# A change to a kernel

A Trainium2 kernel in raw Bass. Each change is traced through the code before it is run; then its result is given, and at the end why.

## The inputs

From the reference program:

~~~python
D_MODEL = 2048
BATCH = 1
SEQ = 256
DEPTH = 2
N_MIXERS = 2
N_LAYERS_A = (DEPTH + 1) // 2
N_LAYERS_B = DEPTH // 2
DSA_PATTERNS = ((128, 1), (512, 4), (2048, 16))
DSA_GROUPS = len(DSA_PATTERNS)
DSA_HEADS = 16
DSA_HEAD_DIM = 128
DSA_WIDTH = DSA_HEADS * DSA_HEAD_DIM
DSA_BLOCK = 128
DSA_IN = 3 * DSA_GROUPS * DSA_WIDTH + DSA_WIDTH
MLA_HEADS = 16
MLA_Q_RANK = 512
MLA_KV_RANK = 512
MLA_NOPE = 128
MLA_ROPE = 64
MLA_V = 128
MLA_WIDTH = MLA_HEADS * MLA_V
MLA_IN = MLA_Q_RANK + MLA_KV_RANK + MLA_ROPE + MLA_WIDTH
MLA_QBLOCK = 128
ROPE_THETA = 10000.0
RMS_EPS = 1e-6
LN_EPS = 1e-5
DEEPNORM_ALPHA = (2 * DEPTH) ** 0.25
DEEPNORM_BETA = (8 * DEPTH) ** -0.25
CHUNK = 64
EPS = 1e-6
NEG = -1e30
CONV_K = 4
HD_A = 128
W_A = D_MODEL // 2
H_A = W_A // HD_A
LOOKBACK = 8
BAND = (LOOKBACK + 1) * CHUNK
REL_MAX = 256
H_B = 4
W_B = D_MODEL // 2
HD_B = W_B // H_B
FORGET_BIAS = 3.0
W_C = D_MODEL // 2
N_BLK_C = 8
BLK_C = W_C // N_BLK_C
C_RG = 8.0
HD_D = 128
def setup_inputs(seed=0):
    out = dict(first_inputs(seed))
    for name, value in second_inputs(seed + 1).items():
        if name != "x":
            out[name + "_2"] = value
    return out
def setup_inputs(seed=0):
    import zlib
    import numpy as np
    out = dict(_drawn_inputs(seed))
    spreads = {}
    factors = {'mla_q_norm': 8.0,
     'mla_kv_norm': 8.0,
     'ev_qn_gain_2': 8.0,
     'ev_kn_gain_2': 8.0,
     'ev_rel_bias_2': 4.734,
     'od_conv_c_b_2': 4.293,
     'od_gate_b_2': 6.961,
     'od_onorm_2': 3.558}
    for name, (base, spread) in spreads.items():
        noise = np.random.default_rng([zlib.crc32(name.encode()), seed]).standard_normal(out[name].shape)
        drawn = base * np.exp(spread * noise) if base else spread * noise
        out[name] = jnp.asarray(drawn.astype(out[name].dtype))
    for name, factor in factors.items():
        out[name] = (out[name] * factor).astype(out[name].dtype)
    return out
~~~

## The kernel

This version passes the check below. Parts that the changes do not touch are left out, as marked.

~~~python
from contextlib import ExitStack
import math
import numpy as np
import concourse.bass as bass
import concourse.mybir as mybir
F32 = mybir.dt.float32
F32R = mybir.dt.float32r
I32 = mybir.dt.int32
ALU = mybir.AluOpType
ACT = mybir.ActivationFunctionType
AX = mybir.AxisListType
P = 128
D = 2048
S = 256
TB = S // P
KT = D // P
N = 512
# ... lines 18 to 20 left out
DEPTH = 2
ALPHA = (2 * DEPTH) ** 0.25
LN_EPS = 1e-5
EPS = 1e-6
THETA = 10000.0
# ... lines 26 to 31 stand in the diff
LAST_UNITS = ((0, 0), (0, 1), (0, 2), (1, 0), (1, 1), (1, 2), (0, 3), (1, 3))
EARLY = (6, 4, 6, 6)
# ... lines 34 to 42 left out
    def up(self, name):
        assert self.names[self.n % len(self.names)] == name, (name, self.names[self.n % len(self.names)])
        self.n += 1
        return self.sem, 1
    def at(self, turn, name):
        return self.sem, turn * len(self.names) + self.place[name] + 1
# ... lines 49 to 103 left out
def bc(ap, dim, n):
    u = ap.unsqueeze(dim)
    shape = list(u.shape)
    shape[dim] = n
    return u.broadcast_to(shape)
def row(v, n):
    return bass.AP(v.tensor, v.offset, [[0, P], [1, n]])
def flat(v):
    return v.rearrange("p a b -> p (a b)")
def build_program(nc, a, out, layers=(0, 1, 2, 3)):
    assert tuple(layers) == (0, 1, 2, 3)
    ctx = ExitStack()
    with ctx:
        def sb(name, shape, dt=F32):
            return ctx.enter_context(nc.sbuf_tensor(name, shape, dt))
        def marks(name, names):
            return Marks(ctx.enter_context(nc.semaphore(name)), names)
# ... lines 121 to 123 left out
        whi = sb("whi", [P, 4, 2, N], F32R)
        wlo = sb("wlo", [P, 4, 2, N], F32R)
        xx = sb("xx", [P, 2, KT, S], F32R)
        xh, xl = xx[:, 0], xx[:, 1]
        x = sb("x", [P, TB, D])
        y = sb("y", [P, TB, D])
        ident = sb("ident", [P, P])
        ones = sb("ones", [P, P])
        nhalf = sb("nhalf", [P, 64])
        small = sb("small", [P, 256])
        stats = sb("stats", [P, TB, 4, 6])
        mv = sb("mv", [P, TB, 2])
        rstd = sb("rstd", [P, TB])
        hrstd = sb("hrstd", [P, TB])
        vec = sb("vec", [P, 256])
# ... lines 139 to 142 left out
        ps = ctx.enter_context(nc.psum_tensor("ps", [P, 8, N], F32))
# ... lines 144 to 156 left out
        hi_done, lo_done, half_done = sem("hi_done"), sem("lo_done"), sem("half_done")
        x_in = [sem(f"x_in{q}") for q in range(4)]
        rows_in = [sem(f"rows_in{q}") for q in range(4)]
        first_in = [sem(f"first_in{h}") for h in range(4)]
        x_out = [sem(f"x_out{q}") for q in range(5)]
        vec_in, tab_in = sem("vec_in"), [sem("pos_in"), sem("inv_in")]
# ... lines 163 to 169 stand in the diff
        m0_g = marks("m0_g", "iota zero first0 first1 band0 band1 same1 same2")
        m0_d = marks("m0_d", "bits0 low0 high0 bits1 low1 high1")
# ... lines 172 to 180 stand in the diff
        hd_a = marks("hd_a", "exp pt")
# ... lines 182 to 257 left out
        class L2:
            HA, W, HB, DB = 8, 1024, 4, 256
            c = Carve()
            bias, braw = c(8, 3 * P), c(8, 3 * P)
# ... lines 262 to 307 left out
        class L3:
# ... lines 309 to 326 left out
            rlow = flat(lane[1].E)[:, S:2 * S]
            rg, rone = flat(lane[1].E)[:, 0:S], flat(lane[1].TRN)[:, 0:S]
            w, w_out = a["od_w_in_2"][0], a["od_w_out_2"][0]
        LNC = Carve(WORK - 2 * D)
# ... lines 331 to 336 stand in the diff
                ("lam", a["od_lambda_2"][0].rearrange("(c p) -> c p", p=P), 8),
                ("ev", a["ev_norm_2"][0].rearrange("(c p) -> c p", p=P), 16),
                ("od", a["od_norm_2"][0].rearrange("(c p) -> c p", p=P), 16),
# ... lines 340 to 353 stand in the diff
        def x_there(layer, g):
            if layer == 0:
                return x_in[g // 2], 16 * TB
            return ln_d.at(layer - 1, f"x{g}") if layer < 3 else add_d.at(2, f"add{(0, 1, 2, 4)[g // 2]}")
# ... lines 358 to 372 left out
        def by_heads(w, p, n):
            places = [(e * P, e * n, P) for e in range(2)] + [(S + e * (n - P), e * n + P, n - P) for e in range(2)]
# ... lines 375 to 409 left out
        def out_bank(s):
            return 2 * (s % 2)
# ... lines 412 to 455 left out
        nothing = iter(())
# ... lines 457 to 460 left out
        def sync(sp):
            first = [half_ for _, halves in list(weights())[0:2] for half_ in halves]
            for q in range(4):
# ... lines 464 to 466 left out
                dst, src = first[q]
# ... lines 468 to 498 left out
        def tensor(pe):
            half = [0]
            def unit(side, k0, n, bank, start, stop, fine=False, then=None):
                for s in range(2):
                    h = half[0]
                    pe.wait_ge(lo_done, h + 1)
                    for l in range(2):
                        k = k0 + 2 * s + l
                        hi, lo = whi[:, h % 4, l, 0:n], wlo[:, h % 4, l, 0:n]
                        for tb in range(TB):
# ... lines 509 to 512 left out
                            if l == 1 and tb == TB - 1:
                                m.then_inc(half_done, 1)
# ... lines 515 to 521 left out
                    if not fine:
                        next(side, None)
            def block_by_rows(side, bank, wait_x):
                for u in range(2):
# ... lines 526 to 532 stand in the diff
                            k = 8 * u + 4 * s + t
                            for c in range(2):
                                cols = slice(c * P, (c + 1) * P)
# ... lines 536 to 544 left out
                        m.then_inc(half_done, 1)
                        half[0] += 1
                        next(side, None)
            def few_columns(side, n, bank, layer=None, between=None):
                for s in range(2):
                    h = half[0]
                    pe.wait_ge(lo_done, h + 1)
                    both_, hi = few_both(h, n), few_high(h, n)
# ... lines 553 to 559 stand in the diff
                        if k == 0:
                            m = pe.matmul(ps[0:n, bank, 0:S], hi[:, t], xl[:, k, :], start=False, stop=False)
                        if t == 7:
                            m.then_inc(half_done, 1)
# ... lines 564 to 568 left out
            def project(side, n, bank, fine=False, then=None):
                for j in range(4):
                    unit(side, 4 * j, n, bank, j == 0, j == 3, fine, then and then(j))
# ... lines 572 to 575 left out
            def keep_warm(n, bank):
                for _ in range(n):
                    pe.matmul(ps[:, bank, 0:P], ident[:, :], ident[:, :], start=True, stop=True)
            def turn_x(layer, groups=range(8)):
                for g in groups:
# ... lines 581 to 606 stand in the diff
                        turn_x(layer, (g + 2,))
            def turning_x(layer):
                def then(j):
                    return (lambda: turn_x(layer, (2 * j, 2 * j + 1))) if j < 3 else None
                return then
# ... lines 612 to 617 left out
            def turning_y(layer, ready):
                def then(j):
                    def turn():
                        for i in (2 * j, 2 * j + 1):
                            if i < EARLY[layer]:
                                if i >= 2:
                                    pe.wait_ge(*yt_d.at(8 * layer + i - 2, "lo"))
                                turn_y(layer, i, *ready[i])
                    return turn
                return then
            def last_unit(k0, bank):
                for tb in range(TB):
                    for s in range(2):
                        h = half[0] + s
                        pe.wait_ge(lo_done, h + 1)
                        for l in range(2):
                            k = k0 + 2 * s + l
                            hi, lo = whi[:, h % 4, l], wlo[:, h % 4, l]
                            o = ps[:, bank + tb, :]
                            pe.matmul(o, xh[:, k, tokens[tb]], hi, start=False, stop=False)
                            pe.matmul(o, xh[:, k, tokens[tb]], lo, start=False, stop=False)
                            m = pe.matmul(o, xl[:, k, tokens[tb]], hi, start=False, stop=s + l == 2)
                        if tb:
                            m.then_inc(half_done, 1)
# ... lines 642 to 647 stand in the diff
                        turn_y(layer, i, *rest)
# ... lines 649 to 652 left out
                pe.wait_ge(*yt_d.at(8 * layer + EARLY[layer] - 1, "lo"))
                for u, (s, m) in enumerate(LAST_UNITS):
                    if u < 3 or u == 6:
                        pe.wait_ge(*yt_d.at(8 * layer + 2 * m + 1, "lo"))
                    if (u, s) in ((0, 0), (3, 1)):
                        pe.wait_ge(*free[s])
                    unit(side, 4 * QUARTERS[layer][m], N, out_bank(s), m == 0, m == 3, fine, {0: more, 4: late}.get(u))
                for s in range(2):
                    pe.wait_ge(*add_d.at(layer, f"add{s}"))
# ... lines 662 to 670 stand in the diff
                scores().then_inc(*hd_p.up("sc"))
                yield from turns(gap)
                pe.wait_ge(*hd_a.at(h, "exp"))
                turned().then_inc(*hd_p.up("tp"))
# ... lines 675 to 681 left out
            def tables():
# ... lines 683 to 685 left out
                pe.transpose(ps[:, 7, P:2 * P], vrows[:, 1, :], ident[:, :]).then_inc(*setup_p.up("vec"))
# ... lines 687 to 695 left out
            def heads0(pair):
                yield
                for hh in range(2):
# ... lines 699 to 705 left out
                    def turned():
                        for b in range(8):
                            m = pe.transpose(flat4[:, b * P:(b + 1) * P], L0.sm[:, b // 4, b % 4 * P:(b % 4 + 1) * P], ident[:, :])
                        return m
# ... lines 710 to 746 left out
            def unit_of_heads(side, kind):
                for s in range(2):
                    h = half[0]
                    pe.wait_ge(lo_done, h + 1)
                    for l in range(2):
                        k = 4 * kind + 2 * s + l
                        first, last = s + l == 0, s + l == 2
                        for g in range(2 if kind else 3):
                            o = ps[:, 2 * kind + g // 2, g % 2 * S:(g % 2 + 1) * S]
                            hi, lo = whi[:, h % 4, l, g * P:(g + 1) * P], wlo[:, h % 4, l, g * P:(g + 1) * P]
# ... lines 757 to 783 left out
                    def turned():
                        for b in range(3):
                            m = pe.transpose(ps[:, Q + 1, b * P:(b + 1) * P], L1.sm[:, b * P:(b + 1) * P], ident[:, :])
                        return m
# ... lines 788 to 856 left out
                    def turned():
                        for b in range(3):
                            m = pe.transpose(ps[:, Q + 1, b * P:(b + 1) * P], L2.sm[:, b * P:(b + 1) * P], ident[:, :])
                        return m
# ... lines 861 to 1054 left out
            def delta_gates():
# ... lines 1056 to 1058 left out
                pe.transpose(ps[:, Q + 1, 16:32], L3.rdec[0:16, P:S], ident[0:16, 0:16]).then_inc(*dg_p.up("cols"))
                yield from turns(16)
                pe.wait_ge(*dg_d.at(0, "gg"))
                pe.transpose(ps[0:8, Q + 2, 0:P], L3.gg[:, 0], ident[:, :])
                pe.transpose(ps[0:8, Q + 2, P:S], L3.gg[:, 1], ident[:, :]).then_inc(*dg_p.up("rg"))
                yield from turns(8)
                pe.wait_ge(*dg_d.at(0, "dec1"))
# ... lines 1066 to 1072 stand in the diff
                    qk3_a.at(2, "qk"), v3_a.at(1, "v"), qk3_a.at(3, "qk"), z3_d.at(0, "z"), z3_d.at(1, "z")]
            for n in range(12):
                pe.wait_ge(*free[n])
                project(side, N, 2 * (n % 2), fine=True,
                        then=turning_y(3, [[z3_d.at(2, "mul")], [], [], [], [], []]) if n == 11 else None)
            last_product(3, side, [yt_d.at(29, "lo"), z3_d.at(3, "z")], [], [z3_d.at(3, "mul")], fine=True)
        def scalar(act):
            half = [0]
            def split(h):
                if h >= 2 * len(widths):
                    return
                u = h // 2
                if h < 4:
                    act.wait_ge(first_in[h], 16)
                else:
                    act.wait_ge(raw_in[u % 4], loaded[u + 4])
                if h >= 4:
                    act.wait_ge(half_done, h - 3)
                n = widths[u]
                act.copy(whi[:, h % 4, :, 0:n] if n > FEW else few_high(h, n),
                         whole_half(raw[:, u % 4, 2 * (h % 2):2 * (h % 2) + 2], n)).then_inc(hi_done, 1)
# ... lines 1094 to 1103 left out
            def unit(side, fine=False, then=None):
                for s in range(2):
                    for step in range(3 if fine else 1):
                        if step == (1 if fine else 0):
                            split(half[0] + AHEAD)
                        next(side, None)
                    half[0] += 1
                    if fine:
                        next(side, None)
                    if s == 1 and then is not None:
                        then()
                    if not fine:
                        next(side, None)
            def few_columns(side, between=None):
                for s in range(2):
# ... lines 1119 to 1122 left out
                    if s == 0 and between is not None:
                        between()
            def project(side, fine=False, then=None):
                for j in range(4):
# ... lines 1127 to 1133 stand in the diff
                        for l in range(2):
                            k = 2 * g + l
                            m = act.activation(xh[:, k, :], ps[:, 4 + g % 4, l * S:(l + 1) * S], ACT.Copy,
                                               scale=vcol(GAINS[layer], 1, k))
                    m.then_inc(*xt_a.up("hi"))
            def turning_x(layer):
                def then(j):
                    return (lambda: turn_x(layer, (2 * j, 2 * j + 1))) if j < 3 else None
                return then
            def turn_y(layer, i):
                place, bank = y_place(layer, i)
                act.wait_ge(*yt_p.at(8 * layer + i, "t"))
                act.copy(in_order(layer, xh, place), turned_back(layer, bank)).then_inc(*yt_a.up("hi"))
# ... lines 1147 to 1154 left out
            def last_product(layer, side, fine=False):
# ... lines 1156 to 1161 left out
                        turn_y(layer, i)
# ... lines 1163 to 1187 stand in the diff
                for tb, w in enumerate(parts):
                    m = act.activation(w, w, ACT.Exp, bias=nb[:, tb:tb + 1], scale=scale, accum_out=den[:, tb:tb + 1])
# ... lines 1190 to 1198 left out
            def gate(turn, src, c, scratch, half_scale=None):
                if half_scale is None:
                    act.activation(y[:, :, c], src, ACT.Copy, scale=0.5).then_inc(*g1_a.up("half"))
                    if turn:
                        act.wait_ge(*g1_d.at(turn - 1, "gate"))
                    act.activation(scratch, src, ACT.Tanh, scale=0.5).then_inc(*g1_a.up("tanh"))
# ... lines 1205 to 1212 left out
            def scaled(dst, src):
                for tb in range(TB):
                    m = act.activation(dst(tb), src(tb), ACT.Copy, scale=rstd[:, tb:tb + 1])
                return m
# ... lines 1217 to 1223 stand in the diff
                        m.then_inc(*rms_a.up("sq"))
# ... lines 1225 to 1630 left out
        def vector(dve):
            half = [0]
            def split(h):
                if h >= 2 * len(widths):
                    return
                dve.wait_ge(hi_done, h + 1)
                n = widths[h // 2]
                hi = whi[:, h % 4, :, 0:n] if n > FEW else few_high(h, n)
                dve.tensor_tensor(wlo[:, h % 4, :, 0:n] if n > FEW else few_low(h, n),
                                  whole_half(raw[:, h // 2 % 4, 2 * (h % 2):2 * (h % 2) + 2], n),
                                  hi.bitcast(F32), ALU.subtract).then_inc(lo_done, 1)
# ... lines 1642 to 1650 left out
            def unit(side, fine=False, then=None):
                for s in range(2):
                    for step in range(3 if fine else 1):
                        if step == (2 if fine else 0):
                            split(half[0] + AHEAD)
                        next(side, None)
                    half[0] += 1
                    if fine:
                        next(side, None)
                    if s == 1 and then is not None:
                        then()
                    if not fine:
                        next(side, None)
# ... lines 1664 to 1671 left out
            def project(side, fine=False, then=None):
                for j in range(4):
# ... lines 1674 to 1680 stand in the diff
                    else:
                        for l in range(2):
                            k = 2 * g + l
                            m = dve.scalar_tensor_tensor(out=xl[:, k, :], in0=ps[:, 4 + g % 4, l * S:(l + 1) * S],
                                                         scalar=vcol(GAINS[layer], 1, k), in1=xh[:, k, :].bitcast(F32),
                                                         op0=ALU.mult, op1=ALU.subtract)
                    m.then_inc(*xt_d.up("lo"))
            def turning_x(layer):
                def then(j):
                    return (lambda: turn_x(layer, (2 * j, 2 * j + 1))) if j < 3 else None
                return then
            def turn_y(layer, i):
                place, bank = y_place(layer, i)
                dve.wait_ge(*yt_a.at(8 * layer + i, "hi"))
                dve.tensor_tensor(in_order(layer, xl, place), turned_back(layer, bank),
                                  in_order(layer, xh, place).bitcast(F32), ALU.subtract).then_inc(*yt_d.up("lo"))
# ... lines 1697 to 1704 left out
            def last_product(layer, side, alpha, fine=False):
# ... lines 1706 to 1712 left out
                def add(q):
                    b = out_bank(q)
                    c = slice(q * N, (q + 1) * N)
# ... lines 1716 to 1721 stand in the diff
                        dve.wait_ge(*add_d.at(layer, f"add{q}"))
                        for tb in range(TB):
# ... lines 1724 to 1805 stand in the diff
                if h:
# ... lines 1807 to 1811 left out
                dve.tensor_scalar(nb, mx, -scale, None, ALU.mult).then_inc(*hd_d.up("nb"))
# ... lines 1813 to 1825 left out
            def squares(layer):
                yield from turns(6)
                dve.wait_ge(*rms_a.at(layer - 2, "sq"))
                dve.tensor_scalar(rstd[:, :], small[:, 0:2], 1.0 / D, EPS, ALU.mult, ALU.add).then_inc(*rms_d.up("mean"))
                dve.wait_ge(*rms_g.at(layer - 2, "pow"))
                dve.tensor_scalar(hrstd[:, :], rstd[:, :], 0.5, None, ALU.mult).then_inc(*rms_d.up("half"))
# ... lines 1832 to 1844 left out
                dve.tensor_scalar(L0.kk, L0.ang, 1 / two_pi, magic, ALU.mult, ALU.add).then_inc(*rope_d.up("k0"))
# ... lines 1846 to 1864 left out
            def masks(i, dil):
                dve.wait_ge(*(m0_d.at(0, "high0") if i else m0_g.at(0, "zero")))
# ... lines 1867 to 1871 left out
            def tables():
# ... lines 1873 to 1881 left out
                cosines()
# ... lines 1883 to 1888 stand in the diff
                    dve.wait_ge(*s0_d.at(pair, f"sum{n}"))
# ... lines 1890 to 2062 left out
                dve.tensor_tensor(L2.gif, L2.gif, bc(L2.ifb, 1, TB), ALU.add).then_inc(*mg_d.up("bias"))
# ... lines 2064 to 2203 left out
            def delta(pair):
# ... lines 2205 to 2208 left out
                KINDS = (("q", v.QT), ("k", v.KT), ("v", v.VT))
# ... lines 2210 to 2351 left out
                dve.tensor_scalar(L3.hgb, vcol("gb", 16), 0.5, None, ALU.mult).then_inc(*c3_d.up("gb"))
# ... lines 2353 to 2388 left out
        def gpsimd(pool):
# ... lines 2390 to 2399 left out
            pool.memset(L0.mask, 0.0).then_inc(*m0_g.up("zero"))
            pool.wait_ge(*m0_g.at(0, "zero"))
# ... lines 2402 to 2416 left out
            for pair in range(8):
                for n in range(6):
# ... lines 2419 to 2423 left out
                    pool.tensor_tensor(L0.t1, L0.h[:, n], bc(L0.cosa, 1, 2), ALU.mult).then_inc(*p0_g.up(f"cos{n}"))
            def layer_norm(layer, last_head):
# ... lines 2426 to 2433 stand in the diff
            pool.memset(L1.kpt[0], 0.0)
            pool.memset(L1.kpt[1], 0.0).then_inc(*m1_g.up("pad"))
            pool.wait_ge(*m1_g.at(0, "zero"))
# ... lines 2437 to 2439 left out
            pool.tensor_tensor(small[:, 4:8], small[:, 4:8], nhalf[:, 0:4], ALU.pow).then_inc(*la_g.up("pow"))
            for quad in range(4):
                pool.wait_ge(*e1_a.at(quad, "out2"))
                pool.wait_ge(*(p1_d.at(quad - 1, "r") if quad else la_d.at(0, "k")))
                pool.tensor_tensor(L1.t1, L1.qr, bc(L1.cost, 1, 2), ALU.mult).then_inc(*p1_g.up("cos"))
            layer_norm(1, 31)
            pool.wait_ge(*ln_d.at(1, "x7"))
# ... lines 2447 to 2450 left out
            pool.memset(L2.maskt, 0.0).then_inc(*c2_g.up("zero"))
            pool.wait_ge(*c2_g.at(0, "zero"))
# ... lines 2453 to 2461 left out
            pool.tensor_tensor(rstd[:, :], rstd[:, :], nhalf[:, 0:TB], ALU.pow).then_inc(*rms_g.up("pow"))
            for pair in range(4):
                pool.wait_ge(*p2_d.at(pair, "mean"))
                pool.tensor_tensor(small[:, 56:64], small[:, 56:64], nhalf[:, 0:8], ALU.pow).then_inc(*p2_g.up("pow"))
# ... lines 2466 to 2484 left out
            pool.tensor_tensor(rstd[:, :], rstd[:, :], nhalf[:, 0:TB], ALU.pow).then_inc(*rms_g.up("pow"))
# ... lines 2486 to 2503 left out
                pool.tensor_tensor(sc[:, 0:8], sc[:, 0:8], nhalf[:, 0:8], ALU.pow).then_inc(*dg.up("pow"))
# ... lines 2505 to 2547 left out
~~~

## The check

Each version is built for the chip and then run in the instruction-level simulator with its race detector on. The run must end, and the outputs must be finite and agree with the reference within bounds. A version can fail by a data race, a semaphore race, a deadlock, NaN or inf, wrong values, a read of memory that it has not written, or a refusal by the build. The simulator fills memory that was never written with NaN and refuses most reads of bytes that still belong to an earlier tile.

## Change 1, to the kernel above

~~~diff
--- before.py
+++ after.py
@@ -26,6 +26,7 @@
 Q = 4
 AHEAD = 3
 FEW = 64
+PARTS = 3
 IN_ORDER = tuple(range(KT // 2))
 ORDERS = (IN_ORDER, (4, 5, 6, 7, 0, 1, 2, 3), IN_ORDER, IN_ORDER)
 QUARTERS = ((0, 1, 2, 3), (2, 3, 0, 1), (0, 1, 2, 3), (0, 1, 2, 3))
@@ -163,7 +164,7 @@
         ln_in, l2_in, l3_in = [sem("lng_in"), sem("lnb_in")], [sem("relb_in"), sem("ifb_in")], \
             [sem("gw_in"), sem("alog_in"), sem("dtb_in"), sem("onorm_in")]
         const = marks("const", "zero ident ones nhalf")
-        setup_d = marks("setup_d", "zero vec")
+        setup_d = marks("setup_d", "zero vec gain bias")
         setup_p = marks("setup_p", "vec")
         rope_d = marks("rope_d", "pos ang*2 k0 k1 r*3 lim rc gt sub end")
         rope_a, rope_p = marks("rope_a", "raw tab"), marks("rope_p", "tab")
@@ -172,9 +173,10 @@
         xt_p, xt_a, xt_d = marks("xt_p", "t"), marks("xt_a", "hi"), marks("xt_d", "lo")
         yt_p, yt_a, yt_d = marks("yt_p", "t"), marks("yt_a", "hi"), marks("yt_d", "lo")
         add_d, out_p = marks("add_d", "add*5"), marks("out_p", "half")
-        st_d = marks("st_d", "stats aggr var h")
-        ln_g, ln_a, ln_d = marks("ln_g", "pow"), marks("ln_a", "q*3"), \
-            marks("ln_d", "g0 x0 g1 x1 g2 x2 g3 x3 g4 x4 g5 x5 g6 x6 g7 x7")
+        st_d = marks("st_d", "stats0 aggr0 var0 h0 stats1 aggr1 var1 h1")
+        xt_t = marks("xt_t", "f")
+        ln_g, ln_a, ln_d = marks("ln_g", "pow0 pow1 gain bias"), marks("ln_a", "n00 n10 n20 n01 n11 n21 q*3"), \
+            marks("ln_d", "g3 x3 g4 x4 g5 x5 g6 x6 g7 x7")
         rms_a, rms_g, rms_d = marks("rms_a", "sq"), marks("rms_g", "pow"), marks("rms_d", "mean half")
         hd_p = marks("hd_p", "sc tp pv")
         hd_d = marks("hd_d", "mx nb rden fin")
@@ -331,6 +333,8 @@
         ln_gain, ln_bias = LNC(D), LNC(D)
         vrows = y[:, 0, 0:2 * P].rearrange("p (g c) -> p g c", g=2)
         rows = [("cd", a["od_conv_d_w_2"][0].rearrange("j (c p) -> (j c) p", p=P), 96),
+                *((f"{kind}{layer}", a[f"ln_{kind}"][layer - 1][0:PARTS * S].rearrange("(c p) -> c p", p=P), 2 * PARTS)
+                  for layer in (1, 2) for kind in "gb"),
                 ("cw", a["od_conv_c_w_2"][0].rearrange("j (c p) -> (j c) p", p=P), 32),
                 ("cb", a["od_conv_c_b_2"][0].rearrange("(c p) -> c p", p=P), 8),
                 ("gb", a["od_gate_b_2"][0].rearrange("(c p) -> c p", p=P), 16),
@@ -340,14 +344,29 @@
                 ("qn", a["ev_qn_gain_2"], 1), ("kn", a["ev_kn_gain_2"], 1),
                 ("mq", a["mla_q_norm"][0].rearrange("(c p) -> c p", p=P), 4),
                 ("mk", a["mla_kv_norm"][0].rearrange("(c p) -> c p", p=P), 4)]
+        FIRST_ROWS = 96 + 8 * PARTS
         places, at = {}, 0
         for name, _, n in rows:
-            places[name] = P * (at >= 96) + at - 96 * (at >= 96)
+            places[name] = P * (at >= FIRST_ROWS) + at - FIRST_ROWS * (at >= FIRST_ROWS)
             at += n
         VEC_IN = 16 * len(rows)
         def vcol(name, n, k=0):
             return vec[:, places[name] + k:places[name] + k + n]
         GAINS = {2: "ev", 3: "od"}
+        def part_gain(layer, k):
+            return vcol("g1", 1, k) if layer == 1 else small[:, 96 + k:97 + k]
+        def part_bias(layer, k):
+            return vcol("b1", 1, k) if layer == 1 else small[:, 104 + k:105 + k]
+        def xt_turn(layer, g, tb=None):
+            if layer in (1, 2):
+                return (8, 19)[layer - 1] + (g + PARTS if tb is None else PARTS * tb + g)
+            return g if layer == 0 else 30 + g
+        def exact(g, tb):
+            o = (PARTS * tb + g) * S
+            return y[:, 0, o:o + S].rearrange("p (l t) -> p l t", l=2)
+        def part_of_bank(g, tb, l):
+            o = tb * S + l * P
+            return ps[:, 4 + g, o:o + P]
         tokens = [slice(tb * P, (tb + 1) * P) for tb in range(TB)]
         def head_scales(h):
             return [small[:, 16 + 8 * (h % 4) + 2 * i:18 + 8 * (h % 4) + 2 * i] for i in range(4)]
@@ -526,7 +545,7 @@
                     for s in range(2):
                         h = half[0]
                         if wait_x:
-                            pe.wait_ge(*xt_d.at(2 * h + 1, "lo"))
+                            pe.wait_ge(*xt_d.at(xt_turn(0, 2 * h + 1), "lo"))
                         pe.wait_ge(lo_done, h + 1)
                         hi, lo = block_half(whi[:, h % 4]), block_half(wlo[:, h % 4])
                         for t in range(4):
@@ -553,7 +572,7 @@
                     for t in range(8):
                         k = 8 * s + t
                         if layer is not None and k % 2 == 0:
-                            pe.wait_ge(*xt_d.at(8 * layer + k // 2, "lo"))
+                            pe.wait_ge(*xt_d.at(xt_turn(layer, k // 2), "lo"))
                         if k:
                             pe.matmul(ps[0:n, bank, 0:S], hi[:, t], xl[:, k, :], start=False, stop=False)
                         m = pe.matmul(ps[0:low_at(n) + n, bank, 0:S], both_[:, t], xh[:, k, :], start=k == 0, stop=k == KT - 1)
@@ -581,26 +600,51 @@
                     if layer in (1, 2) or g % 2 == 0:
                         pe.wait_ge(*x_there(layer, g))
                     if g >= 4:
-                        pe.wait_ge(*xt_d.at(8 * layer + g - 4, "lo"))
+                        if layer in (1, 2) and g - 4 < PARTS:
+                            pe.wait_ge(*xt_d.at(xt_turn(layer, g - 4, 1), "lo"))
+                        else:
+                            pe.wait_ge(*xt_d.at(xt_turn(layer, g - 4), "lo"))
                     four(4 + g % 4, lambda l, tb: x[:, tb, (2 * g + l) * P:(2 * g + l + 1) * P]).then_inc(*xt_p.up("t"))
+            def turn_part(layer, g, tb):
+                pe.wait_ge(*ln_a.at(layer - 1, f"n{g}{tb}"))
+                for l in range(2):
+                    k = 2 * g + l
+                    m = pe.transpose(part_of_bank(g, tb, l), x[:, tb, k * P:(k + 1) * P], ident[:, :])
+                m.then_inc(*xt_p.up("t"))
             def first_slab(layer):
-                keep_warm(14, 7)
-                turn_x(layer, (0,))
-                keep_warm(6, 7)
-                for g in range(8):
+                def three(h, g, l, tb):
+                    k = 2 * g + l
+                    o, hi, lo = ps[:, tb, :], whi[:, h % 4, l], wlo[:, h % 4, l]
+                    pe.matmul(o, xh[:, k, tokens[tb]], hi, start=k == 0, stop=False)
+                    pe.matmul(o, xh[:, k, tokens[tb]], lo, start=False, stop=False)
+                    return pe.matmul(o, xl[:, k, tokens[tb]], hi, start=False, stop=k == KT - 1)
+                for g in range(PARTS):
+                    h = half[0] + g
+                    pe.wait_ge(*xt_d.at(xt_turn(layer, g, 0), "lo"))
+                    pe.wait_ge(lo_done, h + 1)
+                    three(h, g, 0, 0)
+                    if g == 2:
+                        turn_part(layer, 0, 1)
+                    three(h, g, 1, 0)
+                    if g == 0:
+                        turn_part(layer, 2, 0)
+                turn_part(layer, 1, 1)
+                for g in range(PARTS):
+                    pe.wait_ge(*xt_d.at(xt_turn(layer, g, 1), "lo"))
+                    three(half[0], g, 0, 1)
+                    three(half[0], g, 1, 1).then_inc(half_done, 1)
+                    half[0] += 1
+                    if g == 0:
+                        turn_part(layer, 2, 1)
+                    else:
+                        turn_x(layer, (g + 2,))
+                for g in range(PARTS, 8):
                     h = half[0]
-                    pe.wait_ge(*xt_d.at(8 * layer + g, "lo"))
+                    pe.wait_ge(*xt_d.at(xt_turn(layer, g), "lo"))
                     pe.wait_ge(lo_done, h + 1)
                     for l in range(2):
-                        k = 2 * g + l
-                        hi, lo = whi[:, h % 4, l], wlo[:, h % 4, l]
                         for tb in range(TB):
-                            o = ps[:, tb, :]
-                            pe.matmul(o, xh[:, k, tokens[tb]], hi, start=k == 0, stop=False)
-                            pe.matmul(o, xh[:, k, tokens[tb]], lo, start=False, stop=False)
-                            m = pe.matmul(o, xl[:, k, tokens[tb]], hi, start=False, stop=k == KT - 1)
-                        if k == 0:
-                            turn_x(layer, (1,))
+                            m = three(h, g, l, tb)
                     m.then_inc(half_done, 1)
                     half[0] += 1
                     if g < 6:
@@ -642,6 +686,25 @@
                     if tb == 0:
                         m.then_inc(*out_p.up("half"))
                 half[0] += 2
+            def last_units(k0, bank, layer):
+                for tb in range(TB):
+                    for s in range(4):
+                        h = half[0] + s
+                        pe.wait_ge(lo_done, h + 1)
+                        for l in range(2):
+                            k = k0 + 2 * s + l
+                            hi, lo = whi[:, h % 4, l], wlo[:, h % 4, l]
+                            o = ps[:, bank + tb, :]
+                            pe.matmul(o, xh[:, k, tokens[tb]], hi, start=False, stop=False)
+                            pe.matmul(o, xh[:, k, tokens[tb]], lo, start=False, stop=False)
+                            m = pe.matmul(o, xl[:, k, tokens[tb]], hi, start=False, stop=k == KT - 1)
+                            if tb and l == 0 and s >= 2:
+                                turn_part(layer + 1, s - 2, 0)
+                        if tb:
+                            m.then_inc(half_done, 1)
+                    if tb == 0:
+                        m.then_inc(*out_p.up("half"))
+                half[0] += 4
             def last_product(layer, side, free, rest, ended, fine=False):
                 def more():
                     for i in range(EARLY[layer], 6):
@@ -662,9 +725,12 @@
                     if layer == 2 or s == 0:
                         project(nothing, N, out_bank(s), fine=fine, then=turning_x(3) if s else None)
                         continue
-                    for j in range(3):
+                    for j in range(3 if layer == 3 else 2):
                         unit(nothing, 4 * j, N, out_bank(s), j == 0, False, fine)
-                    last_unit(12, out_bank(s))
+                    if layer == 3:
+                        last_unit(12, out_bank(s))
+                    else:
+                        last_units(8, out_bank(s), layer)
             def attend(h, scores, turned, pv, gap, last):
                 if h:
                     pe.wait_ge(*hd_a.at(h - 1, "pt"))
@@ -1066,7 +1132,7 @@
                 pe.transpose(ps[:, Q + 2, 0:8], L3.rdec[0:8, 0:P], ident[0:8, 0:8])
                 pe.transpose(ps[:, Q + 2, 8:16], L3.rdec[0:8, P:S], ident[0:8, 0:8]).then_inc(*dg_p.up("dcol"))
                 yield
-            pe.wait_ge(*xt_d.at(8 * 3 + 4, "lo"))
+            pe.wait_ge(*xt_d.at(xt_turn(3, 4), "lo"))
             few_columns(nothing, 16, Q, 3, between=lambda: turn_x(3, (6, 7)))
             side = lanes(delta_gates, delta, lru, lambda n: nothing)
             free = [add_d.at(2, "add2"), add_d.at(2, "add4"), x3_a.at(0, "x"), x3_a.at(1, "x"), qk3_a.at(0, "qk"), v3_a.at(0, "v"), qk3_a.at(1, "qk"),
@@ -1127,7 +1193,7 @@
                     unit(side, fine, then and then(j))
             def turn_x(layer, groups=range(8)):
                 for g in groups:
-                    act.wait_ge(*xt_p.at(8 * layer + g, "t"))
+                    act.wait_ge(*xt_p.at(xt_turn(layer, g), "t"))
                     if layer < 2:
                         m = act.copy(xh[:, 2 * g:2 * g + 2, :], ps[:, 4 + g % 4, :].rearrange("p (l t) -> p l t", l=2))
                     else:
@@ -1163,25 +1229,57 @@
                 for u in range(8):
                     unit(side, fine, {0: more, 4: late}.get(u))
                 for s in range(2):
-                    project(nothing, fine, turning_x(3) if layer == 2 and s else None)
+                    if layer >= 2 or s == 0:
+                        project(nothing, fine, turning_x(3) if layer == 2 and s else None)
+                        continue
+                    for j in range(2):
+                        unit(nothing, fine)
+                    split(half[0] + AHEAD)
+                    half[0] += 4
             def first_slab(layer):
-                def normalise(q, tb):
-                    v = x[:, tb, q * N:(q + 1) * N]
+                def normalised(tb, c):
+                    v = x[:, tb, c]
                     return act.activation(v, v, ACT.Identity, bias=hrstd[:, tb:tb + 1], scale=rstd[:, tb:tb + 1])
-                act.wait_ge(*st_d.at(layer - 1, "h"))
-                normalise(1, 0)
-                turn_x(layer, (0,))
-                normalise(1, 1).then_inc(*ln_a.up("q0"))
-                normalise(2, 0)
-                normalise(2, 1).then_inc(*ln_a.up("q1"))
-                normalise(3, 0)
-                turn_x(layer, (1,))
-                normalise(3, 1).then_inc(*ln_a.up("q2"))
+                def part(g, tb):
+                    normalised(tb, slice(g * S, (g + 1) * S)).then_inc(*ln_a.up(f"n{g}{tb}"))
+                def quarter(q):
+                    for tb in range(TB):
+                        m = normalised(tb, slice(max(q * N, PARTS * S), (q + 1) * N))
+                    m.then_inc(*ln_a.up(f"q{q - 1}"))
+                def turned(g, tb):
+                    act.wait_ge(*xt_p.at(xt_turn(layer, g, tb), "t"))
+                    for l in range(2):
+                        k = 2 * g + l
+                        m = act.activation(xh[:, k, tokens[tb]], part_of_bank(g, tb, l), ACT.Identity,
+                                           bias=part_bias(layer, k), scale=part_gain(layer, k))
+                    m.then_inc(*xt_a.up("hi"))
+                split(half[0])
+                act.wait_ge(*st_d.at(layer - 1, "h0"))
+                act.wait_ge(*setup_d.at(0, "bias"))
+                part(0, 0)
+                split(half[0] + 1)
+                part(1, 0)
+                turned(0, 0)
+                turned(1, 0)
+                part(2, 0)
+                split(half[0] + 2)
+                turned(2, 0)
+                act.wait_ge(*st_d.at(layer - 1, "h1"))
+                part(0, 1)
+                part(1, 1)
+                turned(0, 1)
+                part(2, 1)
+                turned(1, 1)
+                quarter(1)
                 for g in range(8):
                     split(half[0] + AHEAD)
                     half[0] += 1
-                    if g < 6:
+                    if g == 0:
+                        turned(2, 1)
+                    elif g < 6:
                         turn_x(layer, (g + 2,))
+                    if g < 2:
+                        quarter(g + 2)
             def attend(h, parts, scale, pt, tbank, gap, last):
                 mx, nb, den, rden = head_scales(h)
                 act.wait_ge(*hd_d.at(h, "nb"))
@@ -1217,7 +1315,9 @@
             def squares(layer):
                 for tb in range(TB):
                     if tb == 0:
-                        for g in range(1, 8, 2):
+                        if layer == 2:
+                            act.wait_ge(*ln_g.at(1, "bias"))
+                        for g in range(3 if layer == 2 else 1, 8, 2):
                             act.wait_ge(*x_there(layer, g))
                     m = act.activation(y[:, tb], x[:, tb], ACT.Square, accum_out=small[:, tb:tb + 1])
                     if tb == TB - 1:
@@ -1674,7 +1774,7 @@
                     unit(side, fine, then and then(j))
             def turn_x(layer, groups=range(8)):
                 for g in groups:
-                    dve.wait_ge(*xt_a.at(8 * layer + g, "hi"))
+                    dve.wait_ge(*xt_a.at(xt_turn(layer, g), "hi"))
                     if layer < 2:
                         m = dve.tensor_tensor(xl[:, 2 * g:2 * g + 2, :], ps[:, 4 + g % 4, :].rearrange("p (l t) -> p l t", l=2),
                                               xh[:, 2 * g:2 * g + 2, :].bitcast(F32), ALU.subtract)
@@ -1716,6 +1816,8 @@
                     dve.wait_ge(half_done, half[0])
                     if layer == 0:
                         dve.wait_ge(rows_in[q], 16)
+                    elif layer < 3 and q < 2:
+                        dve.wait_ge(*ln_g.at(layer - 1, "bias"))
                     dve.scalar_tensor_tensor(out=x[:, :, c], in0=x[:, :, c], scalar=alpha, in1=ps[:, b:b + 2, :],
                                              op0=ALU.mult, op1=ALU.add).then_inc(*add_d.up(f"add{q}"))
                     if alpha != 1.0:
@@ -1724,82 +1826,86 @@
                             m = dve.bn_stats(stats[:, tb, q], x[:, tb, c])
                 def last_add():
                     c = slice(3 * N, D)
-                    if layer == 0:
-                        dve.wait_ge(rows_in[3], 16)
                     for tb in range(TB):
-                        if tb == 0 and layer != 2:
-                            dve.wait_ge(*out_p.at(min(layer, 2), "half"))
-                        else:
-                            dve.wait_ge(half_done, half[0])
+                        dve.wait_ge(half_done, half[0])
                         dve.scalar_tensor_tensor(out=x[:, tb, c], in0=x[:, tb, c], scalar=alpha, in1=ps[:, out_bank(3) + tb, :],
                                                  op0=ALU.mult, op1=ALU.add).then_inc(*add_d.up(f"add{3 + tb}"))
-                        if alpha != 1.0:
-                            dve.wait_ge(*add_d.at(layer, f"add{3 + tb}"))
-                            m = dve.bn_stats(stats[:, tb, 3], x[:, tb, c])
-                    if alpha != 1.0:
-                        m.then_inc(*st_d.up("stats"))
                 for u in range(8):
                     unit(side, fine, {0: more, 4: late, 6: lambda: add(0), 7: lambda: add(1)}.get(u))
                 project(nothing, fine)
                 add(2)
-                if layer == 2:
-                    project(nothing, fine, turning_x(3))
+                if layer >= 2:
+                    project(nothing, fine, turning_x(3) if layer == 2 else None)
                     last_add()
                     return
-                for j in range(3):
+                for j in range(2):
                     unit(nothing, fine)
                 split(half[0] + AHEAD)
-                half[0] += 2
-                last_add()
+                half[0] += 4
             def first_slab(layer):
                 turn = layer - 1
                 def columns(g):
                     return slice(g * S, (g + 1) * S)
-                def centred(g):
-                    for tb in range(TB):
-                        v = x[:, tb, columns(g)]
-                        m = dve.scalar_tensor_tensor(out=v, in0=v, scalar=mv[:, tb, 0:1], in1=ln_gain[:, columns(g)],
-                                                     op0=ALU.subtract, op1=ALU.mult)
-                    m.then_inc(*ln_d.up(f"g{g}"))
-                def scaled(g):
-                    dve.wait_ge(*ln_d.at(turn, f"g{g}"))
-                    for tb in range(TB):
-                        v = x[:, tb, columns(g)]
-                        m = dve.scalar_tensor_tensor(out=v, in0=v, scalar=rstd[:, tb:tb + 1], in1=ln_bias[:, columns(g)],
-                                                     op0=ALU.mult, op1=ALU.add)
-                    m.then_inc(*ln_d.up(f"x{g}"))
+                def measured(tb):
+                    c = slice(3 * N, D)
+                    if tb == 0:
+                        dve.wait_ge(*out_p.at(turn, "half"))
+                    else:
+                        dve.wait_ge(half_done, half[0])
+                    if turn == 0:
+                        dve.wait_ge(rows_in[3], 16)
+                    dve.scalar_tensor_tensor(out=x[:, tb, c], in0=x[:, tb, c], scalar=ALPHA, in1=ps[:, out_bank(3) + tb, :],
+                                             op0=ALU.mult, op1=ALU.add).then_inc(*add_d.up(f"add{3 + tb}"))
+                    dve.wait_ge(*add_d.at(turn, f"add{3 + tb}"))
+                    dve.bn_stats(stats[:, tb, 3], x[:, tb, c]).then_inc(*st_d.up(f"stats{tb}"))
+                    dve.wait_ge(*st_d.at(turn, f"stats{tb}"))
+                    dve.bn_aggr(mv[:, tb, :], flat(stats[:, tb])).then_inc(*st_d.up(f"aggr{tb}"))
+                    dve.wait_ge(*st_d.at(turn, f"aggr{tb}"))
+                    dve.tensor_scalar(rstd[:, tb:tb + 1], mv[:, tb, 1:2], LN_EPS, None, ALU.add).then_inc(*st_d.up(f"var{tb}"))
+                def shift(tb):
+                    dve.wait_ge(*ln_g.at(turn, f"pow{tb}"))
+                    dve.scalar_tensor_tensor(out=hrstd[:, tb:tb + 1], in0=mv[:, tb, 0:1], scalar=-1.0, in1=rstd[:, tb:tb + 1],
+                                             op0=ALU.mult, op1=ALU.mult).then_inc(*st_d.up(f"h{tb}"))
+                def turned(g, tb):
+                    dve.wait_ge(*xt_a.at(xt_turn(layer, g, tb), "hi"))
+                    for l in range(2):
+                        k = 2 * g + l
+                        m = dve.tensor_scalar(exact(g, tb)[:, l], part_of_bank(g, tb, l), part_gain(layer, k), part_bias(layer, k),
+                                              ALU.mult, ALU.add)
+                    m.then_inc(*xt_t.up("f"))
+                    dve.wait_ge(*xt_t.at(turn * 2 * PARTS + PARTS * tb + g, "f"))
+                    dve.tensor_tensor(xl[:, 2 * g:2 * g + 2, tokens[tb]], exact(g, tb),
+                                      xh[:, 2 * g:2 * g + 2, tokens[tb]].bitcast(F32), ALU.subtract).then_inc(*xt_d.up("lo"))
                 def gain_and_bias(g):
                     v = x[:, :, columns(g)]
                     dve.wait_ge(*ln_a.at(turn, f"q{g // 2 - 1}"))
                     dve.tensor_tensor(v, v, bc(ln_gain[:, columns(g)], 1, TB), ALU.mult).then_inc(*ln_d.up(f"g{g}"))
                     dve.wait_ge(*ln_d.at(turn, f"g{g}"))
                     dve.tensor_tensor(v, v, bc(ln_bias[:, columns(g)], 1, TB), ALU.add).then_inc(*ln_d.up(f"x{g}"))
-                dve.wait_ge(*st_d.at(turn, "stats"))
-                for tb in range(TB):
-                    m = dve.bn_aggr(mv[:, tb, :], flat(stats[:, tb]))
-                m.then_inc(*st_d.up("aggr"))
-                dve.wait_ge(*st_d.at(turn, "aggr"))
-                dve.tensor_scalar(rstd[:, :], mv[:, :, 1], LN_EPS, None, ALU.add).then_inc(*st_d.up("var"))
+                measured(0)
+                shift(0)
+                split(half[0])
+                split(half[0] + 1)
+                turned(0, 0)
+                measured(1)
+                turned(1, 0)
+                split(half[0] + 2)
+                turned(2, 0)
+                shift(1)
                 for load in ln_in:
                     dve.wait_ge(load, 16 * layer)
-                centred(0)
-                dve.wait_ge(*ln_g.at(turn, "pow"))
-                dve.scalar_tensor_tensor(out=hrstd[:, :], in0=mv[:, :, 0], scalar=-1.0, in1=rstd[:, :],
-                                         op0=ALU.mult, op1=ALU.mult).then_inc(*st_d.up("h"))
-                scaled(0)
-                centred(1)
-                turn_x(layer, (0,))
-                scaled(1)
-                gain_and_bias(2)
-                split(half[0] + AHEAD - 1)
-                turn_x(layer, (1,))
+                turned(0, 1)
+                turned(1, 1)
+                gain_and_bias(3)
                 for g in range(8):
                     split(half[0] + AHEAD)
                     half[0] += 1
-                    if g < 5:
-                        gain_and_bias(g + 3)
-                    if g < 6:
+                    if g == 0:
+                        turned(2, 1)
+                    elif g < 6:
                         turn_x(layer, (g + 2,))
+                    if g < 4:
+                        gain_and_bias(g + 4)
             def attend(h, parts, scale, fin, gap, last):
                 mx, nb, den, rden = head_scales(h)
                 dve.wait_ge(*hd_p.at(h, "sc"))
@@ -1883,6 +1989,10 @@
                 yield from turns(10)
                 dve.wait_ge(*setup_p.at(0, "vec"))
                 dve.tensor_copy(vec[:, :], ps[:, 7, 0:2 * P]).then_inc(*setup_d.up("vec"))
+                dve.wait_ge(*setup_d.at(0, "vec"))
+                n = 2 * PARTS
+                dve.tensor_tensor(small[:, 96:96 + n], vcol("g2", n), vcol("ev", n), ALU.mult).then_inc(*setup_d.up("gain"))
+                dve.tensor_tensor(small[:, 104:104 + n], vcol("b2", n), vcol("ev", n), ALU.mult).then_inc(*setup_d.up("bias"))
                 yield
             def rope0(pair):
                 for n in range(6):
@@ -2426,8 +2536,16 @@
                 pool.wait_ge(*hd_d.at(last_head, "fin"))
                 pool.dma_start(ln_gain, row(a["ln_g"][layer], D)).then_inc(ln_in[0], 16)
                 pool.dma_start(ln_bias, row(a["ln_b"][layer], D)).then_inc(ln_in[1], 16)
-                pool.wait_ge(*st_d.at(layer, "var"))
-                pool.tensor_tensor(rstd[:, :], rstd[:, :], nhalf[:, 0:TB], ALU.pow).then_inc(*ln_g.up("pow"))
+                for tb in range(TB):
+                    pool.wait_ge(*st_d.at(layer, f"var{tb}"))
+                    pool.tensor_tensor(rstd[:, tb:tb + 1], rstd[:, tb:tb + 1], nhalf[:, 0:1], ALU.pow).then_inc(*ln_g.up(f"pow{tb}"))
+                c = slice(0, PARTS * S)
+                for load in ln_in:
+                    pool.wait_ge(load, 16 * (layer + 1))
+                pool.wait_ge(*xt_p.at(xt_turn(layer + 1, PARTS - 1, 1), "t"))
+                pool.tensor_tensor(x[:, :, c], x[:, :, c], bc(ln_gain[:, c], 1, TB), ALU.mult).then_inc(*ln_g.up("gain"))
+                pool.wait_ge(*ln_g.at(layer, "gain"))
+                pool.tensor_tensor(x[:, :, c], x[:, :, c], bc(ln_bias[:, c], 1, TB), ALU.add).then_inc(*ln_g.up("bias"))
             layer_norm(0, 15)
             pool.wait_ge(*ln_d.at(0, "x7"))
             pool.memset(L1.mask, 0.0).then_inc(*m1_g.up("zero"))
~~~

### Trace

1. The diff in order.
 - `PARTS = 3`; `setup_d` gains "gain bias".
 - `st_d`, `ln_g`, `ln_a` are split by token block; `xt_t` is new; `ln_d` loses g0..x2.
 - `rows` gains 24 rows. Helpers `part_gain`, `part_bias`, `xt_turn`, `exact` (in `y`) and `part_of_bank` (banks 4 to 6) arrive.
 - Turn indices go through `xt_turn`.
 - PE: `turn_part`, a new `first_slab`, and `last_units` over four halves.
 - ACT and DVE: new `first_slab`, shortened `last_product`; `squares` waits for Pool.
 - DVE: `small[96:102]` and `small[104:110]` are filled.
 - Pool: pow per block, then gain and bias on x columns 0..767.

2. Turn numbering. Layer 0 has 8 turns (0..7). Layer 1 has six parts plus groups 3..7, 11 turns (8..18). Layer 2 starts at 19 and ends at 29; layer 3 starts at 30. PE issue order is (0,0), (1,0) in `last_units`, (2,0) after g=0, (0,1) inside g=2, (1,1), (2,1), then groups 3, 4, 5, 6, 7. ACT and DVE take `turned` in the same order. `xt_turn(1,3)` = 8+6 = 14, the seventh. The counts agree.

3. Mark order. `st_d`: `measured(0)` gives stats0, aggr0, var0; `shift(0)` h0; `measured(1)` and `shift(1)` the rest. `ln_a`: parts 00, 10, 20, 01, 11, 21, then quarters 1, 2, 3 as q0..q2. `quarter(1)` starts at max(512, 768) = 768, exactly group 3. `gain_and_bias(3)` asks for q0, 4 and 5 for q1, 6 and 7 for q2. `ln_g`: pow0, pow1, gain, bias. `xt_t`: index 6*turn + 3*tb + g. `setup_d` keeps vec at value 2. All asserts hold.

4. Could the last product hang? Let H be the half count at its end. ACT and DVE do four unit splits up to H-2, then `split(H-1)`, whose ACT wait is `half_done` >= H-4, met before `last_units`. PE pass tb=0 needs `lo_done` up to H and then raises `out_p`. In pass tb=1 PE raises H-3 and H-2, then s=2 waits n00. ACT needs `split(H)` (H-3) and h0, which needs `out_p` and pow0. Then n10 needs `split(H+1)`, wait H-2, already raised. PE reaches H. DVE `measured(1)` waits H; its earlier `turned(0,0)` needs only transpose (0,0) and ACT. No cycle.

5. First slab onwards. ACT `split(H+2)` waits H-1, met. PE g=0 waits `xt_d` (0,0), multiplies, and transposes (2,0) after n20. g=1 waits (1,0), which follows `measured(1)`. g=2 waits (2,0), then transposes (0,1), whose n01 needs h1; DVE gives h1 after `turned(2,0)`. Then the tb=1 loop: g=0 releases H+1 and transposes (2,1); ACT `split(H+3)` needs H. g=1 turns group 3 after x3, g=2 turns group 4 after x4, which DVE computes in its g=0 from q1 of ACT's g=0. x6 needs q2, made in ACT's g=1 after group 3 is turned. The middle trip g=3 turns group 5, and g=5 turns group 7 after x7 from DVE's g=3. It all unwinds. Splits cover H..H+10 once each.

6. Do PE writes share a bank with readers? The Trainium skill on PSUM forbids two engines in one bank even at disjoint columns. Bank 4 holds tb=0 in columns 0..255 and tb=1 in 256..511. `turn_part(layer, 0, 1)` comes after PE's wait on `xt_d` (2,0), so ACT and DVE have finished banks 4, 5 and 6 for tb=0. ACT reads each part before DVE, by `xt_a`. Reuse by groups 4, 5, 6 waits `xt_turn(layer, g - 4, 1)`; group 7 waits group 3. Banks 4 to 6 hold no unread y transpose, since u=6 waited for lo of turn 7. Closed.

7. Output banks. `measured(0)` reads bank 2 while PE writes bank 3; `measured(1)` waits H. The slab's matmuls into bank 0 follow `xt_d` (0,0), after `add(2)`. Bank 1 starts after (0,1). Banks 2 and 3 are next written after that. Clean.

8. Are `xh`/`xl` overwritten while `last_units` reads them? It reads k 8..15. `turned` writes k 0..5 only, after `xt_p`; matmuls complete in program order, so the units over k 0..7 are done. k 6 and above are written after the slab began. That explains `k0` = 8.

9. `exact`: last offset (3+2)*256 = 1280, end 1536, inside 2048 of `y[:,0]`. PE's y transposes precede. The next printed writer, `squares(2)`, waits x7, which follows DVE's last `exact` read. Each `exact` write is waited through `xt_t`.

10. x columns 0..767. Pool waits transpose (2,1), which followed n21, and both `ln_in`. Readers afterwards: `add(0)` and `add(1)` wait `ln_g` bias at layer-1, `squares(2)` at 1. Column group 3 of `add(1)` is DVE's, ordered through x3. No printed reader is missed. In layer 2, `part_gain` is g2*ev and the bias b2*ev, matching the ev scale of `turn_x`; values agree up to fp32 rounding.

11. Vector rows: 96 + 4*6 = 120 = FIRST_ROWS, within 128, and `cw` starts at 128, as many columns as before in the second group. ACT waits bias, and DVE inherits it through `xt_a`. The loading DMA loop is left out. `small[96:110]` must survive to layer 2; printed uses are 0..7, 16..47 and 56..63, others are omitted.

12. Does anyone overwrite `ln_gain` while Pool now reads it? It lies at the end of the work area, which heads also use. Pool's own `memset(L1.mask)` follows Pool's wait on `ln_g` gain, but other engines' first writes in L1 and L2 used to be ordered only behind DVE's x7. The carve lines are left out, so overlap cannot be shown. This stays a residual risk.

13. Layers 2 and 3: `last_add` waits `half_done` for both blocks; PE still raises it for layer 3 through `last_unit`. `out_p` indices 0 and 1 suffice. `tensor_scalar` takes two fp32 pointer scalars, allowed; Pool touches SBUF only.

14. Weighing: no printed line produces a fault. The riskiest new access is the tb=1 transpose into a half-read bank, closed by `xt_d` (2,0); next are Pool's late reads of `ln_gain`, open only on omitted lines. The forecast is a pass, with a race as the alternative.

Verdict before the run: it passes the check (chance of passing: 77 in 100).

### Result

The version passed the check.

## Why change 1 passed

A near version failed with a data race:

~~~text
PsumBankConflict: PSUM bank conflict (core 0): Activation READ(ps) and the earlier DVE READ(ps) both use PSUM bank 4, partitions 0-31, and nothing orders them: the earlier instruction is DVE instruction #746 and engine Activation is only synchronized with DVE instructions through #744.
[cut]
~~~

From that version to this one (the hunks that bear on the fault; 2 others are left out):

~~~diff
--- before.py
+++ after.py
@@ -1229,9 +1249,8 @@
                 def turned(g, tb):
                     act.wait_ge(*xt_p.at(xt_turn(layer, g, tb), "t"))
-                    for dst in (exact(g, tb), xh[:, 2 * g:2 * g + 2, tokens[tb]])[tb:]:
-                        for l in range(2):
-                            k = 2 * g + l
-                            m = act.activation(dst[:, l], part_of_bank(g, tb, l), ACT.Identity,
-                                               bias=part_bias(layer, k), scale=part_gain(layer, k))
+                    for l in range(2):
+                        k = 2 * g + l
+                        m = act.activation(xh[:, k, tokens[tb]], part_of_bank(g, tb, l), ACT.Identity,
+                                           bias=part_bias(layer, k), scale=part_gain(layer, k))
                     m.then_inc(*xt_a.up("hi"))
                 split(half[0])
@@ -1849,14 +1868,11 @@
                                              op0=ALU.mult, op1=ALU.mult).then_inc(*st_d.up(f"h{tb}"))
                 def turned(g, tb):
-                    n = xt_turn(layer, g, tb)
-                    if tb:
-                        dve.wait_ge(*xt_p.at(n, "t"))
-                        for l in range(2):
-                            k = 2 * g + l
-                            m = dve.tensor_scalar(exact(g, tb)[:, l], part_of_bank(g, tb, l), part_gain(layer, k), part_bias(layer, k),
-                                                  ALU.mult, ALU.add)
-                        m.then_inc(*xt_t.up("f"))
-                        dve.wait_ge(*xt_t.at(PARTS * turn + g, "f"))
-                    dve.wait_ge(*xt_a.at(n, "hi"))
+                    dve.wait_ge(*xt_a.at(xt_turn(layer, g, tb), "hi"))
+                    for l in range(2):
+                        k = 2 * g + l
+                        m = dve.tensor_scalar(exact(g, tb)[:, l], part_of_bank(g, tb, l), part_gain(layer, k), part_bias(layer, k),
+                                              ALU.mult, ALU.add)
+                    m.then_inc(*xt_t.up("f"))
+                    dve.wait_ge(*xt_t.at(turn * 2 * PARTS + PARTS * tb + g, "f"))
                     dve.tensor_tensor(xl[:, 2 * g:2 * g + 2, tokens[tb]], exact(g, tb),
                                       xh[:, 2 * g:2 * g + 2, tokens[tb]].bitcast(F32), ALU.subtract).then_inc(*xt_d.up("lo"))
~~~

The easiest place to break is the pair of PSUM reads in `turned`. For one part, ACT reads `part_of_bank(g, tb, l)` into `xh`, and DVE reads the same bank into `exact(g, tb)`. The passing version opens the DVE function with `dve.wait_ge(*xt_a.at(xt_turn(layer, g, tb), "hi"))`, an increment that ACT's last read of the part carries, so DVE follows ACT. In the other direction, `turn_part(layer, 0, 1)` follows PE's wait on `xt_d` of part (2,0), so ACT cannot begin the tb=1 read of bank 4 before DVE has finished the tb=0 one.

The near version let DVE start its tb=1 read on `dve.wait_ge(*xt_p.at(n, "t"))`, the same event ACT waits for, and placed the `xt_a` wait after that read. For tb=0 its DVE did not read PSUM here. The message names an Activation read and an earlier DVE read of bank 4 with nothing ordering them; the pair is likely part (0,1). The rule is in the message, and the Trainium skill's PSUM page agrees: ScalarE and VectorE reads of one bank and quadrant collide, read against read included.

On a chip. No chip run of this version is shown, and a pass in the simulator leaves that open.

The trace in hindsight. The forecast was right. Step 6 decided it: "ACT reads each part before DVE, by `xt_a`" is the line whose displacement raced in the near version, while step 14 ranked the tb=1 transpose as riskier. Step 9 has one false statement: "The next printed writer, `squares(2)`". For layer 1, `gate` is printed too and writes `y[:, :, c]` through `act.activation(y[:, :, c], src, ACT.Copy, scale=0.5)`; its callers are left out. The other numbers recount correctly: turns 8 to 18 and 19 to 29, rows 96 + 24 = 120, `exact` ending at 1536, splits H to H+10. Steps 11 and 12 rested on left-out lines about `small` and the place of `ln_gain`; the pass settles both for the simulator only.

To carry over. When ScalarE and VectorE both read one PSUM tile after a transpose, check that one waits for the other's completion, not only for the TensorE increment, and that the bank's next fill waits for the later reader.
